# A change to a kernel

A Trainium2 kernel in raw Bass. Each change is traced through the code before it is run; then its result is given, and at the end why.

## The inputs

From the reference program:

~~~python
D_MODEL = 1024
BATCH = 1
SEQ = 512
DEPTH = 2
DEC_BATCH = 1
DEC_SEQ = 64
PAST_LEN = 512
CHUNK = 64
N_A_LAYERS = DEPTH // 2
N_B_LAYERS = DEPTH - N_A_LAYERS
M_HEADS = 8
M_DV = D_MODEL // M_HEADS
M_DK = M_DV // 2
M_IN = 2 * M_HEADS * M_DK + 2 * D_MODEL + 2 * M_HEADS
A_HEADS = 8
A_DH = D_MODEL // (2 * A_HEADS)
N_BUCKETS = 32
MAX_DISTANCE = 128
Q_BLOCK = 128
D_FF = -(-8 * D_MODEL // (3 * 256)) * 256
EPS = 1e-6
NEG_BIG = -1e30
kernel_name = 'yoco_mlstm_diffattn_stream_step'
_drawn_inputs = setup_inputs
def setup_inputs(seed: int = 0) -> dict:
    key = jax.random.key(seed)
    ks = jax.random.split(key, 40)
    def nrm(k, shape, scale):
        return jax.random.normal(k, shape, jnp.float32) * scale
    def gain(k, shape):
        return 1.0 + nrm(k, shape, 0.02)
    fan = D_MODEL ** -0.5
    b_in = nrm(ks[12], (N_A_LAYERS, M_HEADS), 0.1)
    b_f = jnp.linspace(3.0, 6.0, M_HEADS, dtype=jnp.float32)[None, :] + nrm(ks[13], (N_A_LAYERS, M_HEADS), 0.1)
    return {
        'x_prompt': nrm(ks[0], (BATCH, SEQ, D_MODEL), 1.0),
        'x_sample': nrm(ks[1], (DEC_BATCH, DEC_SEQ, D_MODEL), 1.0),
        'c_prompt': nrm(ks[2], (BATCH, D_MODEL), 1.0),
        'c_sample': nrm(ks[3], (DEC_BATCH, D_MODEL), 1.0),
        'state_mlstm_C': nrm(ks[4], (N_A_LAYERS, DEC_BATCH, M_HEADS, M_DK, M_DV), 0.1),
        'state_mlstm_n': nrm(ks[5], (N_A_LAYERS, DEC_BATCH, M_HEADS, M_DK), 0.1),
        'state_mlstm_m': jax.random.uniform(ks[6], (N_A_LAYERS, DEC_BATCH, M_HEADS), jnp.float32, 0.0, 2.0),
        'cache_k': nrm(ks[7], (DEC_BATCH, PAST_LEN, A_HEADS, 2, A_DH), 1.0),
        'cache_v': nrm(ks[8], (DEC_BATCH, PAST_LEN, A_HEADS, 2 * A_DH), 1.0),
        'ada_w': nrm(ks[9], (DEPTH, D_MODEL, 6 * D_MODEL), 0.5 * fan),
        'ada_b': nrm(ks[10], (DEPTH, 6 * D_MODEL), 0.02),
        'norm_g': gain(ks[11], (DEPTH, 2, D_MODEL)),
        'mlstm_w_in': nrm(ks[14], (N_A_LAYERS, D_MODEL, M_IN), fan),
        'mlstm_b_gates': jnp.concatenate([b_in, b_f], axis=-1),
        'mlstm_head_g': gain(ks[15], (N_A_LAYERS, M_HEADS, M_DV)),
        'mlstm_w_out': nrm(ks[16], (N_A_LAYERS, D_MODEL, D_MODEL), fan),
        'kv_norm_g': gain(ks[17], (D_MODEL,)),
        'w_k': nrm(ks[18], (D_MODEL, D_MODEL), fan),
        'w_v': nrm(ks[19], (D_MODEL, D_MODEL), fan),
        'k_norm_g': gain(ks[20], (A_DH,)),
        'attn_w_q': nrm(ks[21], (N_B_LAYERS, D_MODEL, D_MODEL), fan),
        'q_norm_g': gain(ks[22], (N_B_LAYERS, A_DH)),
        'attn_lambda': nrm(ks[23], (N_B_LAYERS, 4, A_DH), 0.1),
        'attn_head_g': gain(ks[24], (N_B_LAYERS, 2 * A_DH)),
        'attn_w_o': nrm(ks[25], (N_B_LAYERS, D_MODEL, D_MODEL), fan),
        'rel_bias': nrm(ks[26], (N_BUCKETS, A_HEADS), 0.5),
        'ffn_w_gate': nrm(ks[27], (DEPTH, D_MODEL, D_FF), fan),
        'ffn_w_up': nrm(ks[28], (DEPTH, D_MODEL, D_FF), fan),
        'ffn_w_down': nrm(ks[29], (DEPTH, D_FF, D_MODEL), D_FF ** -0.5),
    }
def setup_inputs(seed=0):
    import zlib
    import numpy as np
    out = dict(_drawn_inputs(seed))
    spreads = {}
    factors = {'mlstm_head_g': 8.0,
     'kv_norm_g': 2.85,
     'k_norm_g': 2.943,
     'q_norm_g': 8.0,
     'attn_head_g': 99.202,
     'cache_v': 35.438}
    for name, (base, spread) in spreads.items():
        noise = np.random.default_rng([zlib.crc32(name.encode()), seed]).standard_normal(out[name].shape)
        drawn = base * np.exp(spread * noise) if base else spread * noise
        out[name] = __import__('jax').numpy.asarray(drawn.astype(out[name].dtype))
    for name, factor in factors.items():
        out[name] = (out[name] * factor).astype(out[name].dtype)
    return out
~~~

## The kernel

This version passes the check below. Parts that the changes do not touch are left out, as marked.

~~~python
import math
from contextlib import ExitStack
import numpy as np
import concourse.bass as bass
from concourse import mybir
F32 = mybir.dt.float32
F32R = mybir.dt.float32r
ALU = mybir.AluOpType
ACT = mybir.ActivationFunctionType
AX = mybir.AxisListType
P = 128
D = 1024
# ... lines 13 to 18 left out
TT = 5
H = 8
# ... lines 21 to 33 left out
U_AK = U_FFN0 + 2 * FFN_HALF
U_AQ0, U_AV, U_AQ, U_AO = U_AK + 8, U_AK + 10, U_AK + 16, U_AK + 24
U_FFN1 = U_AK + 32
def down_units():
    return [f + hf * FFN_HALF + 2 * FH for f in (U_FFN0, U_FFN1) for hf in range(2)]
def is_down(u):
    return any(d <= u < d + KT for d in down_units())
def stream_index(u):
    d = sum(1 for v in range(u) if is_down(v))
    if is_down(u):
        return d
    moved = 8 if U_AQ0 <= u < U_AV else -2 if U_AV <= u < U_AQ + 2 else 0
    return u - d + moved
ADA_START = 16
ADA_QUADS = 48
C_ID, C_MEAN, C_BLK, C_HEAD, C_OHC, C_CAUSAL, C_SEL2, C_ONE = 0, 128, 256, 384, 512, 576, 704, 768
NCONST = 776
S_NG, S_KVG, S_MHG, S_KG, S_QG, S_AHG, S_BG, S_M0, S_LAM, S_ADAB = 0, 64, 80, 88, 89, 90, 91, 92, 93, 349
NSMALL = S_ADAB + 192
A_IN, A_HN, A_FFN0, A_KV, A_Q, A_O, A_FFN1 = range(7)
BUF = [0, 1, 0, 1, 0, 0, 1]
SHIFT = [0, 0, 1, 0, 1, 0, 1]
# ... lines 56 to 61 stand in the diff
class Steps:
    def __init__(self, eng, sem):
        self.eng, self.sem, self.n, self.turns = eng, sem, 0, 0
    def __call__(self, ins):
        ins.then_inc(self.sem, 1)
        self.n += 1
    def wait(self, but=0):
        self.eng.wait_ge(self.sem, self.turns + (self.n - but))
def loop(eng, count, body, steps=None, per_turn=0):
    if count == 1:
        body(0)
        return
    start = steps.n if steps else 0
    with eng.Fori(0, count) as i:
        if steps:
            steps.turns = i * per_turn
        body(i)
    if steps:
        assert steps.n - start == per_turn, (steps.n - start, per_turn)
        steps.n, steps.turns = start + per_turn * count, 0
def build(nc, x_in, cond, consts, small, oh_line, table, w_stream, w_down, ada_w, c0n_in, kcache, vcache,
          line_dram, y_out, cp_out, cs_out, m_out, k_out, vp_out, vs_out):
    with ExitStack() as ctx:
        sem = lambda name: ctx.enter_context(nc.semaphore(name))
        psum = ctx.enter_context(nc.psum_tensor("psum", [P, 8, 512], F32))
# ... lines 87 to 111 left out
        tmp = new("tmp", [P, 6, T])
# ... lines 113 to 132 left out
        kw = at("kw", [P, TT, H, DK], off + 8 * T * 4)
        vm = at("vm", [P, TT, H, 130], off + (8 * T + TT * H * DK) * 4)
        assert (8 * T + TT * H * (DK + 130)) * 4 <= 2 * FH * T * 4
# ... lines 136 to 154 left out
        v_sb = [at(f"v_sb{nh}", [P, TT, 512], values_at + nh * TT * 512 * 4) for nh in range(2)]
        qn_off = arena + (H * T + TT * D) * 4
# ... lines 157 to 205 left out
        v_tail = sem("v_tail")
# ... lines 207 to 226 left out
        ksq_ready, kms_ready, ky_ready, kz_ready, k_ready = (
            sem(n) for n in ("ksq_ready", "kms_ready", "ky_ready", "kz_ready", "k_ready"))
# ... lines 229 to 264 left out
        ssq, den5, z5, y5, t5, f5 = (tiny[:, c:c + TT] for c in (88, 93, 98, 103, 108, 113))
# ... lines 266 to 273 left out
        rcol = tiny[:, 120:125]
# ... lines 275 to 287 left out
        def wait_evac(eng, u0, i=0):
            if u0 // 2 > 0:
                eng.wait_ge(evac[u0 % 2], i + u0 // 2)
# ... lines 291 to 293 left out
        def _(sp):
# ... lines 295 to 304 left out
            def load_quad(q, parts):
# ... lines 306 to 309 left out
                for j in parts:
                    sp.dma_start(ada_quad[:, j].rearrange("p k c -> p (k c)"), ada_w[ADA_QUADS + 4 * q + j]).then_inc(quad_in, 16)
            def load_pairs(u0, pairs, ada0=None):
                def pair(i):
                    for j in range(2):
                        load_unit(u0 + j, i)
                        if ada0 is not None:
                            load_ada(ada0 + j, i)
# ... lines 318 to 390 left out
            def load_head(h):
# ... lines 392 to 396 left out
                elif h == 1:
                    sp.wait_ge(unit_done, U_AQ + 2)
# ... lines 399 to 406 left out
            for u in range(U_AK, U_AQ + 3):
# ... lines 408 to 419 left out
            for h in range(1, H):
                load_unit(U_AQ + 2 + h) if h < H - 2 else load_out(h - (H - 2))
                load_head(h)
                if h == 1:
                    sp.wait_ge(evac[1], (U_AQ + 2) // 2)
                    sp.wait_ge(v_tail, 4)
                    for nh in range(2):
                        c = slice(512 * nh, 512 * nh + 512)
                        sp.dma_start(vp_out[:, :, c], v_sb[nh][:, 0:4, :]).then_inc(kv_stored, 16)
                        sp.dma_start(vs_out[:, c], v_sb[nh][0:TS, 4, :]).then_inc(kv_stored, 16)
# ... lines 430 to 444 left out
        def _(pool):
            steps = Steps(pool, pool_step)
            def split_unit(u0, i=0, parts=None, used=None):
                s, n = u0 % 2, (FH if is_down(u0) else KT)
                src = raw[:, s, 0:n * P]
                hi, lo = ((parts or w_parts[s])[part][:, 0:n].rearrange("p k c -> p (k c)") for part in range(2))
# ... lines 451 to 453 left out
                elif u0 >= 2 and parts is None:
# ... lines 455 to 472 left out
            split_unit(2, parts=w_q1)
# ... lines 474 to 477 left out
            for h in range(-1, H):
                split_unit(U_AQ + 3 + h)
# ... lines 480 to 533 left out
        def _(pe):
            mm = pe.matmul
            def project(u0, i, parts, nk=KT, shift=0, ready=None, bank=None, k0=0, k1=None, weights=None):
# ... lines 537 to 542 left out
                for k in range(k0, nk if k1 is None else k1):
                    if ready:
                        pe.wait_ge(ready[0], ready[1] + k)
                    for n, (wp, ap) in enumerate(SPLIT3):
                        for half in range(2):
                            n_cols = HT + 2 * (half and shift)
                            last = mm(psum[:, b + half, 0:n_cols], weights[wp][:, k, :],
                                      parts[ap][:, k, half * HT:half * HT + n_cols],
                                      start=(k == 0 and n == 0), stop=(k == nk - 1 and n == 2))
                if k1 is None:
                    last.then_inc(unit_done, 1)
            def matvec(rows, w, done):
                for k in range(KT):
                    for j in range(4):
                        r = slice(32 * j, 32 * j + 32)
                        last = mm(by_unit(rows[r]), cs_col(k), w(k)[:, :, r], start=(k == 0), stop=(k == KT - 1))
                last.then_inc(done, 1)
            def modulate(p):
                for half in range(2):
                    pe.wait_ge(ada_in[half], 16 * (p + 1))
                matvec(pair_rows(p), lambda k: ada_ring[:, :, k, :], ada_mv)
            def modulate_four(q, i=0):
# ... lines 565 to 571 stand in the diff
                        u = u0 + 4 * nh + kp
                        s = u % 2
                        pe.wait_ge(lo_split, u + 1)
                        for kk in range(2):
# ... lines 576 to 590 stand in the diff
                            modulate(ada0 + 2 * nh + kp // 2)
                        if between is not None:
                            between(4 * nh + kp)
            def norm_sums(n):
                pe.wait_ge(acc_done, 8 * n + 8)
                for half in range(2):
                    last = mm(psum[:, 6 + half, 0:HT], mean_sq,
                              tmp[:, 1, half * HT:(half + 1) * HT], start=True, stop=True)
                last.then_inc(ms_ready, 1)
            pe.wait_ge(line_in, 32)
            for half in range(2):
                n = LINE // 2
                mm(psum[0:H, 2 + half, 0:n], tab_sb[:, :], oh_sb[:, half * n:(half + 1) * n],
                   start=True, stop=True).then_inc(line_mm, 1)
            pe.wait_ge(params_ready, 64)
            norm_sums(N_IN)
            def first_step(k):
                if k == 0:
                    pe.wait_ge(line_done, 2)
                for u in range(2):
                    project(u, 0, act[0], ready=(lo_ready[A_IN], 1), k0=k, k1=k + 1 if k < KT - 1 else None)
            def first_pair(g):
# ... lines 613 to 615 left out
                elif g == 2:
# ... lines 617 to 632 left out
            def columns():
                pe.wait_ge(floor_ready, 1)
                for r, c in ((R_A, 0), (R_FLOOR, 40)):
                    for tt in range(TT):
# ... lines 637 to 639 left out
                mm(psum[:, 6, 80:120], one_col[0:H].broadcast_to([H, P]), ends, start=True, stop=True)
                for h in range(H):
                    o, c = DK * (h % 2), 120 + 4 * (h // 2)
                    last = mm(psum[o:o + DK, 6, c:c + 4], ident[0:H, h:h + 1].broadcast_to([H, DK]), wend, start=True, stop=True)
                last.then_inc(acol_mm, 1)
            def turn_keys(tt):
                if tt >= TT:
# ... lines 647 to 658 left out
            project_values(U_V, A_IN, 0, ada0=4, between=turn_keys)
            pe.wait_ge(v_tail, 2)
            pe.wait_ge(vones, 1)
            pe.wait_ge(kw_ready, TT)
# ... lines 663 to 665 left out
            def core_scores(h):
# ... lines 667 to 669 left out
                for j in range(4):
                    mm(psum[:, 2, j * P:(j + 1) * P], k[:, j * P:(j + 1) * P], q[:, j * P:(j + 1) * P], start=True, stop=True)
                mm(psum[0:TS, 3, 0:TS], k[:, TP:T], q[:, TP:T], start=True, stop=True).then_inc(s_ready, 1)
            def core_state(p):
# ... lines 674 to 676 left out
                for j in range(TT):
                    n = P if j < 4 else TS
                    b, c = (3, TS + 129 * j) if j < 3 else (4, P + 129 * (j - 3))
                    for a in range(2):
                        last = mm(psum[a * DK:(a + 1) * DK, b, c:c + 129], kw[0:n, j, 2 * p + a, :], vm[0:n, j, 2 * p + a, 0:129],
                                  start=True, stop=True)
                last.then_inc(state_mm, 1)
            def core_values(h):
# ... lines 685 to 691 left out
                for j in range(TT):
                    n = P if j < 4 else TS
                    if j > 0:
                        mm(out_tile(j), qw[:, p, j * P:j * P + n], c_sb[j - 1][:, a, :] if j < 4 else c0n[:, p, a, :], start=True, stop=False)
                    last = mm(out_tile(j), pbuf[:, h % 2, j * P:j * P + n], vm[:, j, h, 0:129], start=(j == 0), stop=True)
# ... lines 697 to 741 left out
            def out_pair(hf, n):
# ... lines 743 to 745 left out
                def product(j, bank, stop=True):
                    g = 7 * n + j
                    pe.wait_ge(ring_lo, 28 * hf + g + 1)
                    for k in range(MK):
                        for i, (wp, ap) in enumerate(SPLIT3):
                            last = mm(psum[:, bank, 0:HT], w_ring[:, (g + 2) % 4, wp, k, :], mixed(j, ap, k),
                                      start=(k == 0 and i == 0), stop=(stop and k == MK - 1 and i == 2))
                    return last
                def last_tile(j, half, bank, start=False):
                    for i, (wp, ap) in enumerate(SPLIT3):
                        last = mm(psum[:, bank, 0:HT], w_last[j][:, wp, :], hid[ap][:, 2 * MK, half * HT:(half + 1) * HT],
# ... lines 757 to 760 left out
                elif n == 1:
# ... lines 762 to 826 left out
                        project(d + 3, i, hid, nk=FH)
                    loop(pe, KT // 2 - 1, down_pair)
            ffn(U_FFN0, A_FFN0, N_FFN0, 0)
            def head_sums(c0, i=0):
                pe.wait_ge(ksq_ready, i * 2 + (c0 + 1))
                if c0 > 0:
                    pe.wait_ge(ky_ready, i * 2 + c0)
                    pe.wait_ge(kz_ready, i * 2 + c0)
                else:
                    pe.wait_ge(rstd_ready, 3)
                for half in range(2):
                    last = mm(psum[:, 6 + half, 0:HT], cst[:, C_BLK:C_BLK + P], ksq[:, half * HT:(half + 1) * HT],
                              start=True, stop=True)
                last.then_inc(kms_ready, 1)
            def att_scores(g):
                h, qt = divmod(g, 5)
                if qt == 0:
                    pe.wait_ge(stream_in[h % 2], 80 * (h // 2 + 1))
# ... lines 845 to 852 stand in the diff
                    for c in range(2):
                        r = slice(DK * c, DK * c + DK)
                        last = mm(psum[:, b + c, 0:nk], q_sb[r, h % 2, qt * P:(qt + 1) * P], kt_sb[h][r, 0:nk], start=True, stop=True)
                else:
                    for c in range(2):
                        r = slice(DK * c, DK * c + DK)
                        q = q_sb[r, h % 2, TP:T]
                        mm(psum[r, b, 0:HT], q, kc_sb[h % 2][r, 0:HT], start=True, stop=True)
                        mm(psum[r, b + 1, 0:PAST - HT], q, kc_sb[h % 2][r, HT:PAST], start=True, stop=True)
                        last = mm(psum[r, b + 1, PAST - HT:HT], q, kt_sb[h][r, TP:T], start=True, stop=True)
                last.then_inc(sc_mm, 1)
            project(U_AK, 0, act[1], ready=(lo_ready[A_KV], 1))
            pe.wait_ge(ms_read, 2)
            pe.wait_ge(y0_ready, 2)
            pe.wait_ge(mod_ready, 4)
            norm_sums(N_KV)
            for tt in range(TT):
                t0 = min(tt * P, T - P)
                last = mm(psum[:, 4, tt:tt + 1], tmp[:, 1, t0:t0 + P], cst[:, C_MEAN:C_MEAN + 1], start=True, stop=True)
            last.then_inc(ms_ready, 1)
            project(U_AK + 1, 0, act[1])
            head_sums(0)
            def key_pair(i):
                project(U_AK + 2, i, act[1])
                head_sums(1, i)
                project(U_AK + 3, i, act[1])
                head_sums(2, i)
            loop(pe, 3, key_pair)
# ... lines 881 to 889 stand in the diff
                    pe.wait_ge(lo_split, u + 1)
                    if n == 2:
                        pe.wait_ge(kz_ready, H + 2)
                    else:
                        wait_evac(pe, u + 1)
                elif i0 == 24:
                    pe.wait_ge(q_half_read, n - 1)
                for i in range(i0, i1):
                    half, j = divmod(i, 3 * KT)
                    wp, ap = SPLIT3[j % 3]
                    n_cols = HT + 2 * half
                    last = mm(psum[:, 7, 0:n_cols], w_parts[u % 2][wp][:, j // 3, :],
                              act[0][ap][:, j // 3, half * HT:half * HT + n_cols], start=(j == 0), stop=(j == 3 * KT - 1))
                if i1 == 24:
                    last.then_inc(q_half_mm, 1)
                elif i1 == 48:
                    last.then_inc(unit_done, 1)
            def query_sums(n):
                pe.wait_ge(ksq_ready, H + n + 1)
                pe.wait_ge(kz_ready, H + n)
                if n >= 3:
                    pe.wait_ge(oz_ready, n - 2)
                mm(psum[:, 6, :], cst[:, C_BLK:C_BLK + P], ksq[:, 0:TP], start=True, stop=True)
            def query_sums_sample(n, late=False):
                if n >= 2:
                    pe.wait_ge(at_ready, 5 * n - 6 + late)
                mm(psum[:, 4, 384:448], cst[:, C_BLK:C_BLK + P], ksq[:, TP:T], start=True, stop=True).then_inc(kms_ready, 1)
            def att_turn(g):
                h, qt = divmod(g, 5)
# ... lines 919 to 924 stand in the diff
                    pe.wait_ge(o_out, h)
                elif qt == 2 and h >= 1:
                    pe.wait_ge(oz_ready, h)
                p = sc[:, g % 3]
                if qt < 4:
                    for kt in range(qt + 1):
                        last = pe.transpose(psum[:, 4, kt * P:(kt + 1) * P], p[:, kt * P:(kt + 1) * P], ident)
                else:
                    for kt in range(5):
                        n = P if kt < 4 else TS
                        last = mm(psum[0:n, 4, kt * DK:(kt + 1) * DK], p[:, kt * P:kt * P + n], selr[:, h % 2, :],
                                  start=True, stop=True)
                last.then_inc(at_mm, 1)
            def att_values(g):
                h, qt = divmod(g, 5)
                pe.wait_ge(at_ready, g + 1)
                if h >= 1:
                    pe.wait_ge(o_out, h)
                if qt == 4 and h + 2 < H:
                    pe.wait_ge(kz_ready, H + h + 3)
                if qt < 4:
                    for kt in range(qt + 1):
                        last = mm(psum[:, 5, qt * P:(qt + 1) * P], v_sb[h // 4][:, kt, h % 4 * P:(h % 4 + 1) * P],
                                  atr[:, g % 2, kt * P:(kt + 1) * P], start=(kt == 0), stop=(kt == qt))
                else:
                    for kt in range(5):
                        n = P if kt < 4 else TS
                        w = vc_sb[h % 2][:, kt, :] if kt < 4 else v_sb[h // 4][0:TS, 4, h % 4 * P:(h % 4 + 1) * P]
                        last = mm(psum[:, 4, 448:512], w, atr[0:n, g % 2, kt * DK:(kt + 1) * DK], start=(kt == 0), stop=(kt == 4))
                last.then_inc(av_done, 1)
            def att_sums(h):
                pe.wait_ge(osq_ready, h + 1)
                pe.wait_ge(kz_ready, min(2 * H, H + h + 3))
                if h >= 1:
                    pe.wait_ge(oz_ready, h)
                mm(psum[:, 6, :], mean_sq, tmp[:, 0, 0:TP], start=True, stop=True)
            def att_sums_sample(h, late=False):
                pe.wait_ge(o_out, h + 1)
                pe.wait_ge(at_ready, min(5 * H, 5 * h + 6 + late))
                mm(psum[:, 4, 448:512], mean_sq, tmp[:, 0, TP:T], start=True, stop=True).then_inc(oms_ready, 1)
            def out_part(f):
# ... lines 966 to 968 left out
                if f == 0:
                    pe.wait_ge(evac[(U_AQ + 7) % 2], (U_AQ + 7) // 2 + 1)
                    pe.wait_ge(lo_ready[A_O], 4)
                elif n < 3:
                    pe.wait_ge(o_half_read, f)
                elif c == 0:
                    pe.wait_ge(scored, 5 * H)
                for k in range(4):
                    for i, (wp, ap) in enumerate(SPLIT3):
                        last = mm(psum[:, 7 if n < 3 else c, 0:HT], w_parts[u % 2][wp][:, 4 * j + k, :],
                                  head_part(ap, k, half * HT, (half + 1) * HT),
                                  start=(k == 0 and i == 0), stop=(n < 3 and k == 3 and i == 2))
                if c == 3:
                    last.then_inc(unit_done, 1)
                elif n < 3:
                    last.then_inc(o_half_mm, 1)
            def out_tile(n, j, k, bank, start, last_k=False):
                u, part = U_AO + n, OUT_PARTS[n][1]
                for i, (wp, ap) in enumerate(SPLIT3):
                    for half in range(2):
                        last = mm(psum[:, bank + half, 0:HT], w_parts[u % 2][wp][:, 4 * j + k, :],
# ... lines 990 to 996 stand in the diff
                late = p >= H - 2
                if g == 0:
                    query_part(2, 0, 24)
                if g < 5 * H:
                    att_scores(g)
                if p == 0 and s >= 1:
                    if s < 3:
                        query_part(2, 12 * s + 12, 12 * s + 24)
                elif p + 2 < H and p >= 1:
                    query_part(p + 2, *((0, 8), (8, 16), (16, 24), (24, 36), (36, 48))[s])
                if s == 1 and p >= 1 and not late:
                    query_sums(p + 1)
                elif s == 2 and p >= 1:
                    att_values(g - 3)
                elif s == 3 and p >= 1 and not late:
                    att_sums(p - 1)
                if s == 1 and p >= 1 and not late:
                    query_sums_sample(p + 1)
                elif s == 3 and p >= 1 and not late:
# ... lines 1016 to 1023 left out
                elif s == 3 and late:
                    att_sums(p - 1)
                    att_sums_sample(p - 1, late=True)
                if g > 5 * H - 10:
                    out_part(next(parts))
            att_sums(H - 1)
            att_sums_sample(H - 1)
            for f in parts:
# ... lines 1032 to 1041 left out
            for n, banks in ((5, 4), (6, 0), (7, 4)):
                pe.wait_ge(lo_split, U_AO + n + 1)
                for j in range(2):
                    if n != 6:
                        pe.wait_ge(o_x, n - 4 + j)
                    for k in range(4):
                        last = out_tile(n, j, k, banks + 2 * j, n != 6 and k == 0, k == 3)
# ... lines 1049 to 1051 left out
        def _(sa):
# ... lines 1053 to 1066 left out
            def shift_hi(a, c):
                af(act[BUF[a]][0][:, :, T:TW], mod[:, c * KT:(c + 1) * KT, :], ACT.Copy).then_inc(hi_ready[a], 1)
            def scaled_hi(a, scale, m0, i=0):
                m = i * 2 + m0
                for g, c0, c1 in grp:
                    last = af(act[BUF[a]][0][:, m, c0:c1], x[:, m, c0:c1], ACT.Copy, scale=scale(m, g))
# ... lines 1073 to 1086 left out
            for m in range(KT):
                sa.wait_ge(xr_ready, m + 1)
                sa.wait_ge(mod_first, m + 1)
                for g, c0, c1 in grp:
                    last = af(xr[:, m, c0:c1], xr[:, m, c0:c1], ACT.Identity, scale=gain[:, 0, m, g:g + 1], bias=mod[:, m, g:g + 1])
                last.then_inc(xm_ready, 1)
                sa.wait_ge(xm_ready, m + 1)
                af(act[0][0][:, m, 0:T], xr[:, m, :], ACT.Copy).then_inc(hi_ready[A_IN], 1)
# ... lines 1095 to 1100 left out
            steps(af(row(R_T), row(R_T), ACT.Exp, scale=-1.0))
            steps.wait()
            af(row(R_T), row(R_T), ACT.Ln, bias=one_col[0:H]).then_inc(log_ready, 1)
            for m in range(8):
                u = U_Q + m
                sa.wait_ge(unit_done, u + 1)
                af(as2(qk[:, m, :]), halves(2 * (u % 2)), ACT.Copy, scale=1.0 if m < 4 else DK ** -0.5).then_inc(evac[u % 2], 1)
# ... lines 1108 to 1110 left out
                if m == 3:
                    sa.wait_ge(rows_ready, 1)
                    steps(af(row(R_W, P), row(R_W, P), ACT.Exp))
                    af(row(R_FLOOR), row(R_MU), ACT.Exp, scale=-1.0).then_inc(floor_ready, 1)
# ... lines 1115 to 1117 left out
            def mixer_values(nh):
                sa.wait_ge(unit_done, U_V + 4 * nh + 4)
                for tt in (0, 1, 4) if nh == 0 else (4, 0, 1):
                    r = slice(0, P) if tt < 4 else slice(TS, P)
                    n = P if tt < 4 else TS
                    last = af(vm[0:n, tt, 4 * nh:4 * nh + 4, 0:P], psum[r, tt, :].rearrange("p (h e) -> p h e", h=4), ACT.Copy)
                    if tt == 1:
                        last.then_inc(evac[0], 2)
                    elif tt == 4:
                        last.then_inc(v_tail, 1)
            def decay(g):
                sa.wait_ge(dec_masked, g + 1)
                for h in range(4 * g, 4 * g + 4):
                    for j in range(TT):
# ... lines 1132 to 1142 left out
            def core_squares(h):
                sa.wait_ge(den_read, h + 1)
                for j in range(TT):
# ... lines 1146 to 1152 left out
            def core_norm(h):
                sa.wait_ge(f_ready, h + 1)
                for j in range(3):
                    last = af(hn[j], psum[:, 6, 129 * j:129 * j + P], ACT.Copy, scale=f5[:, j:j + 1])
                last.then_inc(hn_act, 1)
            def gated_hi(h):
                sa.wait_ge(vn_ready, h + 1)
                af(act[1][0][:, h, 0:T], hv[:, :], ACT.Copy).then_inc(hi_ready[A_HN], 1)
# ... lines 1161 to 1186 left out
            def feed(u0, norm, feeds, ready=None):
                def pair(i):
                    for j in range(2):
# ... lines 1190 to 1194 left out
                        for a, scale in feeds:
                            scaled_hi(a, scale, j, i)
# ... lines 1197 to 1199 left out
            def hidden(c0, u0):
                def tile(i, first=False):
# ... lines 1202 to 1209 left out
                    af(hid[0][:, i, :], tmp[:, 5, :], ACT.Copy).then_inc(hhi_ready, 1)
                tile(0, first=c0 == 0)
                loop(sa, FH - 1, lambda i: tile(i + 1))
            def ring_part(hf, g):
# ... lines 1214 to 1221 left out
                af(w_ring[:, (g + 2) % 4, 0], w_block(d, name), ACT.Copy).then_inc(ring_hi, 1)
            def hidden_mixed(hf):
                c0, u0 = FH * (2 + hf), U_FFN1 + hf * FFN_HALF
                def tile(i, odd, between=()):
# ... lines 1226 to 1230 left out
                    for g in between:
# ... lines 1232 to 1234 left out
                    af(hid[0][:, i, :], tmp[:, 5 if odd else 1, :], ACT.Copy).then_inc(hhi_ready, 1)
                def two_tiles(i, between=()):
                    tile(i * 2 + 1, True)
                    for m, row_ in enumerate((0, 1)):
                        sa.wait_ge(mix_sum, i * 3 + (3 * MK * hf + 1 + 2 * m))
                        af(mix_hi[:, 2 * m:2 * m + 2, i, :], as2(tmp[:, row_, :]), ACT.Copy).then_inc(mix_hi_ready, 1)
                    tile(i * 2 + 2, False, between)
# ... lines 1242 to 1245 left out
                for g in range(7 * (KT // 2)):
                    n, j = divmod(g, 7)
                    if j == 0:
# ... lines 1249 to 1253 left out
                        af(tmp[:, 0, 0:HT], psum[:, (4, 7)[n % 2], 0:HT], ACT.Copy).then_inc(first_kept, 1)
# ... lines 1255 to 1265 left out
            feed(U_FFN0 + FFN_HALF + 2 * FH, N_KV, [(A_KV, kv_gain), (A_Q, gain_of(2))])
# ... lines 1267 to 1271 left out
                    for g, c0, c1 in grp:
                        steps(af(kq[:, c0:c1], kq[:, c0:c1], ACT.Identity, bias=shift_sb[:, c % 2, g:g + 1]))
                    steps.wait()
                if c >= 1:
                    sa.wait_ge(kms_ready, c)
                af(ksq[:, :], kq, ACT.Square).then_inc(ksq_ready, 1)
            def kq_guess(c):
                sa.wait_ge(kz_ready, c + 1)
                af(tmp[:, 3, :], tmp[:, 2, :], ACT.Abs_reciprocal_sqrt).then_inc(ky_ready, 1)
            norm_guess(N_KV)
            sa.wait_ge(ms_read, N_KV + 2)
            af(ycol, zcol, ACT.Abs_reciprocal_sqrt).then_inc(y0_ready, 1)
            for c in range(H + 2):
                if c >= 1:
                    kq_guess(c - 1)
                kq_square(c, U_AK + c)
            kq_guess(H + 1)
            def att_values_out(nh):
                sa.wait_ge(unit_done, U_AV + 4 * nh + 4)
# ... lines 1291 to 1297 stand in the diff
            sa.wait_ge(rcol_ready, 1)
            att_values_out(0)
            att_values_out(1)
            def query_z(n):
                sa.wait_ge(kms_ready, H + n + 1)
                sa.wait_ge(k_ready, H + n)
                af(zq[:, TP:T], psum[:, 4, 384:448], ACT.Identity, bias=EPSC)
                af(zq[:, 0:TP], psum[:, 6, :], ACT.Identity, bias=EPSC).then_inc(kz_ready, 1)
            def query_guess(n):
                sa.wait_ge(kz_ready, H + n + 1)
                steps(af(yq[:, :], zq[:, :], ACT.Ln))
                steps.wait()
                af(yq[:, :], yq[:, :], ACT.Exp, scale=-0.5).then_inc(ky_ready, 1)
            def att_exp(g):
                h, qt = divmod(g, 5)
                p = sc[:, g % 3]
                sa.wait_ge(scored, g + 1)
                if qt < 4:
                    for c in range(2):
# ... lines 1317 to 1321 left out
            def att_by_key(g):
# ... lines 1323 to 1327 left out
                last = af(atr[:, g % 2, 0:n], psum[:, 4, 0:n], ACT.Copy)
                if qt == 4:
                    last = af(atr[0:TS, g % 2, n:n + DK], psum[0:TS, 4, n:n + DK], ACT.Copy)
                last.then_inc(at_ready, 1)
            def out_sample(h):
# ... lines 1333 to 1335 left out
                af(tmp[:, 5, TP:T], psum[:, 4, 448:512], ACT.Copy)
            def out_prompt(h):
                af(tmp[:, 5, 0:TP], psum[:, 5, :], ACT.Copy).then_inc(o_out, 1)
# ... lines 1339 to 1342 left out
            def z_sample(h):
# ... lines 1344 to 1346 left out
                af(tmp[:, 1, TP:T], psum[:, 4, 448:512], ACT.Identity, bias=EPSC, scale=D / P)
            def z_prompt(h):
                af(tmp[:, 1, 0:TP], psum[:, 6, :], ACT.Identity, bias=EPSC, scale=D / P).then_inc(oz_ready, 1)
            def head_guess(h):
# ... lines 1351 to 1353 left out
                af(tmp[:, 2, :], tmp[:, 2, :], ACT.Exp, scale=-0.5).then_inc(oy_ready, 1)
            def head_hi(h):
                if h == 0:
                    sa.wait_ge(kv_stored, 192)
                elif h == 1:
                    sa.wait_ge(av_done, 20)
                elif h == 4:
                    sa.wait_ge(unit_done, U_AO)
                sa.wait_ge(ov_ready, h + 1)
                af(head_part(0, h), o_place[h][:, :], ACT.Copy, scale=ahg).then_inc(hi_ready[A_O], 1)
            sa.preload_act_table_set("natural_log_exp_and_others")
            hi_at = {(2, 2): 0, (4, 3): 1, (4, 4): 2, (5, 2): 3, (6, 2): 4, (7, 2): 5}
            for g in range(5 * H):
# ... lines 1367 to 1373 left out
                elif s == 2 and out:
                    out_sample(p - 1)
                elif s == 3 and out and not late:
# ... lines 1377 to 1380 left out
                elif s == 3 and late:
                    z_sample(p - 1)
                if s == 0 and p >= 1 and queries:
                    kq_square(H + p + 1, U_AQ + p + 1)
                elif s == 1 and queries:
                    query_guess(p + 1)
                elif s == 2 and out:
                    out_prompt(p - 1)
                elif s == 3 and out:
                    z_prompt(p - 1)
                elif s == 4 and out:
# ... lines 1392 to 1418 left out
        def _(ve):
# ... lines 1420 to 1422 left out
            tt_, ts_, stt = ve.tensor_tensor, ve.tensor_scalar, ve.scalar_tensor_tensor
# ... lines 1424 to 1454 left out
            def norm_rstd(n):
                ve.wait_ge(ms_ready, n + 1 + (n > N_KV))
                ts_(as2(tmp[:, 2, :]), halves(6), EPS, None, ALU.add).then_inc(ms_read, 1)
# ... lines 1458 to 1476 left out
            def scaled_lo(a, scale, m0, i=0):
                m = i * 2 + m0
                ve.wait_ge(hi_ready[a], i * 2 + (m0 + 1 + SHIFT[a]))
                for g, c0, c1 in grp:
                    last = stt(out=act[BUF[a]][1][:, m, c0:c1], in0=x[:, m, c0:c1], scalar=scale(m, g),
# ... lines 1482 to 1486 left out
            def residual(u0, c, norm=None, feeds=()):
                def pair(i):
                    for j in range(2):
# ... lines 1490 to 1498 left out
                        for a, scale in feeds:
                            scaled_lo(a, scale, j, i)
# ... lines 1501 to 1587 left out
            steps(ts_(row(R_NEG), row(R_MU), -1.0, None, ALU.mult))
            steps.wait()
            for j in range(1, 4):
                steps(ts_(row(R_W, j * P, (j + 1) * P), row(R_NEG, j * P, (j + 1) * P), row(R_NEG, j * P - 1, j * P), None, ALU.subtract))
            steps(ts_(row(R_W, TP), row(R_NEG, TP), sml[0:H, S_M0:S_M0 + 1], None, ALU.add))
            steps.wait()
            tt_(row(R_MU), row(R_MU), row(R_B), ALU.add).then_inc(rows_ready, 1)
            def mixer_values(nh):
                ve.wait_ge(unit_done, U_V + 4 * nh + 4)
                for tt in (2, 3) if nh == 0 else (3, 2):
                    last = ve.tensor_copy(vm[:, tt, 4 * nh:4 * nh + 4, 0:P], psum[:, tt, :].rearrange("p (h e) -> p h e", h=4))
# ... lines 1599 to 1604 left out
            steps(ts_(qgs, sml[:, S_QG:S_QG + 1], DK ** -0.5, None, ALU.mult))
            steps(ts_(ahg, sml[:, S_AHG:S_AHG + 1], 1.0 - LAM_INIT, None, ALU.mult))
# ... lines 1607 to 1612 left out
            steps(ts_(ends[:, 4], ident[0:H, 0:H], row(R_NEG, T - 1), None, ALU.mult))
# ... lines 1614 to 1620 left out
            steps(ts_(floor[:, 0:4], f_by_t[:, 0:4], 1e18, None, ALU.min))
            steps(ts_(floor[0:TS, 4], f_by_t[0:TS, 4], 1e18, None, ALU.min))
# ... lines 1623 to 1646 left out
            for tt in range(3, TT):
# ... lines 1648 to 1651 left out
            def core_den(h):
# ... lines 1653 to 1667 left out
                ts_(z5, z5, 1e-36, None, ALU.max).then_inc(z_ready, 1)
# ... lines 1669 to 1671 left out
            def core_norm(h):
                ve.wait_ge(f_ready, h + 1)
                ts_(hn[3], psum[:, 7, 0:P], f5[:, 3:4], None, ALU.mult)
                ts_(hn[4], psum[0:TS, 7, 129:129 + P], f5[0:TS, 4:5], None, ALU.mult).then_inc(hn_dve, 1)
# ... lines 1676 to 1742 left out
            residual(U_FFN0 + FFN_HALF + 2 * FH, GATE_B, N_KV, [(A_KV, kv_gain), (A_Q, gain_of(2))])
            def kq_raw(c, u):
                s = u % 2
                ve.wait_ge(unit_done, u + 1)
                if c >= 2:
                    ve.wait_ge(k_ready, c - 1)
                if c >= H:
                    ve.tensor_copy(shift_sb[:, c % 2, :], psum[:, 2 * s + 1, HT:HT + 2])
                tt_(as2(kf[:, c % 2, :]), halves(2 * s), as2(rstd[:, :]), ALU.mult).then_inc(evac[s], 1)
            def kq_mean(c):
                ve.wait_ge(kms_ready, c + 1)
                if 1 <= c <= H:
                    ve.wait_ge(k_ready, c)
                elif c > H:
                    steps.wait()
                ts_(as2(tmp[:, 2, :]), halves(6), EPS, None, ALU.add).then_inc(kz_ready, 1)
            def kq_finish(c):
                ve.wait_ge(kz_ready, c + 1)
                ve.wait_ge(ky_ready, c + 1)
                root = tmp[:, 0 if c == H else 5, :]
                steps(newton(tmp[:, 3, :], tmp[:, 2, :], tmp[:, 4, :], root))
                if c < H:
                    kq_scale(c, root)
            def kq_scale(c, root):
                steps.wait()
                dst, g = (kt_sb[c][:, :], sml[:, S_KG:S_KG + 1]) if c < H else (q_sb[:, (c - H) % 2, :], qgs)
                stt(out=dst, in0=kf[:, c % 2, :], scalar=g, in1=root, op0=ALU.mult, op1=ALU.mult).then_inc(k_ready, 1)
            def att_score(g):
# ... lines 1771 to 1777 left out
                    ve.wait_ge(at_mm, g - 2)
                if qt < 4:
                    nk = (qt + 1) * P
                    for c in range(2):
                        steps(ve.tensor_tensor_reduce(p[:, c * 512:c * 512 + nk], psum[:, b + c, 0:nk],
                                                      bias_p[h % 2][:, 512 - nk:512], 1.0, -3e38, ALU.add, ALU.max,
                                                      mx[:, g % 3, c:c + 1]))
                    n = 2
                else:
                    steps(ve.tensor_tensor_reduce(as2(p[:, 0:T]), halves(b), as2(bias_s[:, h % 2, :]), 1.0, -3e38,
                                                  ALU.add, ALU.max, mx[:, g % 3, 0:1]))
                    n = 1
                steps.wait()
                ts_(nmx[:, g % 3, 0:n], mx[:, g % 3, 0:n], -1.0, None, ALU.mult).then_inc(scored, 1)
            norm_rstd(N_KV)
            kq_raw(0, U_AK)
            ve.wait_ge(ms_ready, N_KV + 2)
            ts_(zcol, psum[:, 4, 0:TT], EPS, None, ALU.add).then_inc(ms_read, 1)
            ve.wait_ge(ms_read, N_KV + 2)
# ... lines 1797 to 1815 stand in the diff
                    ve.wait_ge(k_ready, H + 1)
                tt_(kf[:, n % 2, 0:HT], psum[:, 7, 0:HT], rstd[:, 0:HT], ALU.mult).then_inc(q_half_read, 1)
            def query_second(n):
                u = U_AQ + n
                ve.wait_ge(unit_done, u + 1)
                ve.tensor_copy(shift_sb[:, n % 2, :], psum[:, 7, HT:HT + 2])
                tt_(kf[:, n % 2, HT:T], psum[:, 7, 0:HT], rstd[:, HT:T], ALU.mult).then_inc(evac[u % 2], 1)
            def query_newton(n):
                ve.wait_ge(kz_ready, H + n + 1)
                ve.wait_ge(ky_ready, H + n + 1)
                steps(tt_(tq[:, :], yq[:, :], yq[:, :], ALU.mult))
                steps.wait()
                steps(stt(out=tq[:, :], in0=tq[:, :], scalar=-0.5, in1=zq[:, :], op0=ALU.mult, op1=ALU.mult))
            def query_finish(n):
                steps.wait()
                steps(stt(out=yq[:, :], in0=tq[:, :], scalar=1.5, in1=yq[:, :], op0=ALU.add, op1=ALU.mult))
                steps.wait()
                stt(out=q_sb[:, n % 2, :], in0=kf[:, n % 2, :], scalar=qgs, in1=yq[:, :],
                    op0=ALU.mult, op1=ALU.mult).then_inc(k_ready, 1)
            def att_weight(g):
# ... lines 1836 to 1841 left out
                if qt < 4:
                    nk = (qt + 1) * P
                    steps(ts_(p[:, 512:512 + nk], p[:, 512:512 + nk], r[:, 1:2], LAMC, ALU.mult, ALU.mult))
# ... lines 1845 to 1847 left out
                else:
                    ts_(selr[:, h % 2, :], cst[:, C_SEL2:C_SEL2 + DK], r[:, 0:1], VEC, ALU.mult, ALU.mult).then_inc(weighted, 1)
# ... lines 1850 to 1878 left out
                        last.then_inc(o_x, 1)
                        if m in (4, 5):
                            ve.wait_ge(o_x, m + 1)
                            ve.sem_inc(evac[m - 4], 4)
                    if m > 0:
                        ve.wait_ge(o_x, m)
                        scaled_lo(A_FFN1, gain_of(3), m - 1)
                        acc_tile(N_FFN1, m - 1)
            lo_at = {(2, 4): 0, (5, 0): 1, (5, 1): 2, (6, 0): 3, (7, 0): 4, (7, 4): 5}
            for g in range(5 * H + 1):
                p, s = divmod(g, 5)
                if g < 5 * H:
                    att_score(g)
                if g > 5 * H - 9:
                    part_to_x(g - (5 * H - 8))
                if g >= 1:
                    att_weight(g - 1)
                if s == (2 if p else 0) and p + 2 < H:
# ... lines 1897 to 1903 stand in the diff
                if (p, s) in lo_at:
                    head_lo(lo_at[p, s])
            part_to_x(9)
            part_to_x(10)
            head_lo(H - 2)
            part_to_x(11)
            z, y, t, o = (tmp[:, n, :] for n in (1, 2, 3, 5))
            ve.wait_ge(oy_ready, H)
            ve.wait_ge(oz_ready, H)
            ve.wait_ge(ov_ready, H - 1)
            steps(newton(y, z, t, t))
            steps.wait()
            tt_(o_place[H - 1][:, :], t, o, ALU.mult).then_inc(ov_ready, 1)
            ve.wait_ge(ov_ready, H)
            head_lo(H - 1)
            shift_lo(A_FFN1, LAYER + SH_B)
            acc_clear(4)
            out_residual()
# ... lines 1922 to 1977 left out
            def residual_pairs(hf):
# ... lines 1979 to 1995 left out
                for g in range(7 * (KT // 2)):
# ... lines 1997 to 2009 left out
                    elif j == 3:
# ... lines 2011 to 2014 left out
                    elif j == 4:
                        add(third, b1, own)
                    elif j == 5:
# ... lines 2018 to 2024 left out
                    elif j == 6:
# ... lines 2026 to 2126 left out
~~~

## The check

Each version is built for the chip and then run in the instruction-level simulator with its race detector on. The run must end, and the outputs must be finite and agree with the reference within bounds. A version can fail by a data race, a semaphore race, a deadlock, NaN or inf, wrong values, a read of memory that it has not written, or a refusal by the build. The simulator fills memory that was never written with NaN and refuses most reads of bytes that still belong to an earlier tile.

## Change 1, to the kernel above

~~~diff
--- before.py
+++ after.py
@@ -56,6 +56,7 @@
 N_IN, N_FFN0, N_KV, N_FFN1 = range(4)
 GATE_A, SH_B, GATE_B, LAYER = 2, 3, 5, 6
 SPLIT3 = ((0, 0), (0, 1), (1, 0))
+V_BANKS = ((4, 5, 2, 3, 0), (1, 6, 4, 5, 0))
 OUT_PARTS = ((0, 0), (1, 0), (3, 0), (2, 0), (0, 1), (1, 1), (2, 1), (3, 1))
 PRODUCTS = ("A11", "A12", "A22", "S2", "S1", "S3", "S4")
 SUM_NO = {"S1": 1, "S2": 2, "S3": 3, "S4": 4}
@@ -565,7 +566,7 @@
                 pe.wait_ge(quad_in, i * 64 + 64 * (q + 1))
                 pe.wait_ge(quad_free, i + (q + 1))
                 matvec(quad_rows, lambda k: ada_quad[:, :, k, :], quad_mv)
-            def project_values(u0, a, tails, ada0=None, between=None):
+            def project_values(u0, a, tails, ada0=None, between=None, free=None, banks=(range(TT), range(TT))):
                 parts = act[BUF[a]]
                 for nh in range(2):
                     for kp in range(4):
@@ -576,15 +577,17 @@
                             k = 2 * kp + kk
                             for tt in range(TT):
                                 t0 = min(tt * P, T - P)
-                                if k == 0 and tt == 0:
+                                if k == 0 and free:
+                                    free(nh, tt)
+                                elif k == 0 and tt == 0:
                                     wait_evac(pe, u0 + 4 * nh + (u0 % 2))
-                                if k == 0 and tt == 2:
+                                elif k == 0 and tt == 2:
                                     wait_evac(pe, u0 + 4 * nh + 1 - (u0 % 2))
-                                if k == 0 and tt == 4 and tails + nh > 0:
+                                elif k == 0 and tt == 4 and tails + nh > 0:
                                     pe.wait_ge(v_tail, tails + nh)
                                 for n, (wp, ap) in enumerate(SPLIT3):
                                     w = w_parts[s][wp][:, 4 * kk:4 * kk + 4].rearrange("p k c -> p (k c)")
-                                    last = mm(psum[:, tt, :], parts[ap][:, k, t0:t0 + P], w,
+                                    last = mm(psum[:, banks[nh][tt], :], parts[ap][:, k, t0:t0 + P], w,
                                               start=(k == 0 and n == 0), stop=(k == KT - 1 and n == 2))
                         last.then_inc(unit_done, 1)
                         if ada0 is not None and kp % 2 == 1:
@@ -845,8 +848,10 @@
                     pe.wait_ge(k_ready, H + h + 1)
                 if g >= 2:
                     pe.wait_ge(scored, g - 1)
+                elif g == 0:
+                    wait_evac(pe, U_AV + 4)
                 else:
-                    wait_evac(pe, U_AQ + 2 + g)
+                    pe.wait_ge(v_tail, 4)
                 b = 2 * ((g + 1) % 2)
                 if qt < 4:
                     nk = (qt + 1) * P
@@ -881,9 +886,19 @@
             project(U_AQ0, 0, act[0], shift=1, ready=(lo_ready[A_Q], 2))
             head_sums(H - 1)
             project(U_AQ0 + 1, 0, act[0], shift=1)
-            head_sums(H)
             pe.wait_ge(rcol_ready, 1)
-            project_values(U_AV, A_KV, 2, between=lambda n: head_sums(H + 1) if n == 0 else None)
+            def values_free(nh, tt):
+                if (nh, tt) == (0, 2):
+                    wait_evac(pe, U_AV)
+                elif (nh, tt) == (0, 4):
+                    wait_evac(pe, U_AV + 1)
+                elif (nh, tt) == (1, 1):
+                    pe.wait_ge(kz_ready, H + 2)
+                elif (nh, tt) == (1, 2):
+                    wait_evac(pe, U_AV + 5)
+                elif (nh, tt) == (1, 4):
+                    pe.wait_ge(v_tail, 3)
+            project_values(U_AV, A_KV, 2, between=lambda n: head_sums(H + n) if n < 2 else None, free=values_free, banks=V_BANKS)
             def query_part(n, i0, i1):
                 u = U_AQ + n
                 if i0 == 0:
@@ -919,6 +934,8 @@
                 pe.wait_ge(weighted, g + 1)
                 if g >= 1:
                     pe.wait_ge(at_ready, g)
+                else:
+                    wait_evac(pe, U_AQ + 2)
                 if qt == 0 and h + 1 < H:
                     pe.wait_ge(kz_ready, H + h + 2)
                 elif qt == 1 and h >= 1:
@@ -990,7 +1007,6 @@
                                   head_part(ap, 4 * part + k, half * HT, (half + 1) * HT),
                                   start=(start and i == 0), stop=(last_k and i == 2))
                 return last
-            pe.wait_ge(v_tail, 4)
             parts = iter(range(16))
             for g in range(5 * H + 3):
                 p, s = divmod(g, 5)
@@ -1291,7 +1307,7 @@
                 for tt in (0, 1, 4):
                     r = slice(0, P) if tt < 4 else slice(TS, P)
                     n = P if tt < 4 else TS
-                    last = af(v_sb[nh][0:n, tt, :], psum[r, tt, :], ACT.Copy, scale=rcol[r, tt:tt + 1])
+                    last = af(v_sb[nh][0:n, tt, :], psum[r, V_BANKS[nh][tt], :], ACT.Copy, scale=rcol[r, tt:tt + 1])
                     if tt == 1:
                         last.then_inc(evac[0], 2)
                 last.then_inc(v_tail, 1)
@@ -1797,19 +1813,22 @@
             ve.wait_ge(y0_ready, N_KV + 2)
             newton(ycol, zcol, tcol, rcol).then_inc(rcol_ready, 1)
             ve.wait_ge(rcol_ready, 1)
-            for c in range(1, H + 2):
+            for c in range(1, H + 1):
                 kq_mean(c - 1)
                 kq_raw(c, U_AK + c)
                 kq_finish(c - 1)
+            kq_raw(H + 1, U_AQ0 + 1)
+            kq_mean(H)
+            kq_finish(H)
             kq_mean(H + 1)
             kq_finish(H + 1)
             for nh in range(2):
                 ve.wait_ge(unit_done, U_AV + 4 * nh + 4)
+                if nh == 1:
+                    kq_scale(H, tmp[:, 0, :])
                 for tt in (2, 3):
-                    last = ts_(v_sb[nh][:, tt, :], psum[:, tt, :], rcol[:, tt:tt + 1], None, ALU.mult)
+                    last = ts_(v_sb[nh][:, tt, :], psum[:, V_BANKS[nh][tt], :], rcol[:, tt:tt + 1], None, ALU.mult)
                 last.then_inc(evac[1], 2)
-            kq_scale(H, tmp[:, 0, :])
-            kq_scale(H + 1, tmp[:, 5, :])
             def query_first(n):
                 ve.wait_ge(q_half_mm, n - 1)
                 if n == 2:
@@ -1897,7 +1916,9 @@
                     query_first(p + 2)
                 elif s == 4 and p + 2 < H:
                     query_second(p + 2)
-                if s == 2 and 1 <= p < H - 1:
+                if g == 2:
+                    kq_scale(H + 1, tmp[:, 5, :])
+                elif s == 2 and 1 <= p < H - 1:
                     query_newton(p + 1)
                 elif s == 3 and 1 <= p < H - 1:
                     query_finish(p + 1)
~~~

### Trace

1. Hunks in order.
 - `V_BANKS` names the PSUM bank of each value tile: (4,5,2,3,0), then (1,6,4,5,0).
 - `project_values` gains `free` and `banks`, and its three waits become an `elif` chain.
 - `att_scores` has new waits for g=0 (evac) and g=1 (`v_tail`).
 - `head_sums(H)` moves after value step 0 and `head_sums(H + 1)` after step 1. `values_free` replaces the waits.
 - `att_turn(0)` gains an evac wait, and `pe.wait_ge(v_tail, 4)` before the loop goes.
 - ACT and VE read `V_BANKS[nh][tt]`.
 - On VE, `kq_raw(9)` comes before `kq_mean(8)`, `kq_scale(8)` sits before the second values, and `kq_scale(9)` runs at g=2.

2. The parity of U_AV decides what `wait_evac` waits for. `split_unit(2, parts=w_q1)` marks unit 2 as the second query, so U_Q appears to be 1. Groups of eight units and even FFN halves then keep U_AK odd. The old `wait_evac(pe, U_AQ + 2 + g)` guarded bank `b = 2` at g=0, and `kq_raw` ties bank 2 to odd units, which agrees. The constants are left out, but both lines point to odd. So U_AK, U_AQ0, U_AV and U_AQ are odd: U_AQ0 uses banks 2,3 and U_AQ0+1 uses banks 0,1.

3. `project_values` with `free=None` (the mLSTM call): the old tests at tt 0, 2, 4 were exclusive, so the `elif` chain is the same. The default banks `range(TT)` index to tt.

4. First half, nh=0.
 - tt=0, bank 4: the last reader was `zcol` on VE. PE waits `rcol_ready` 1, which follows `ms_read` and the newton, so the bank is free.
 - tt=1, bank 5: no line shown in the key phase uses it. Earlier users lie before FFN0, whose data the KV norm consumed. The lines for pair and quad rows are left out; the `mod_ready` 4 wait precedes this.
 - tt=2, bank 2: `wait_evac(pe, U_AV)` is evac[1] >= U_AV//2, which counts the odd units below U_AV, U_AQ0 included. tt=3 follows.
 - tt=4, bank 0: `wait_evac(pe, U_AV + 1)` is evac[0] >= (U_AV+1)/2, which includes U_AQ0+1.

5. Can that last wait deadlock? It needs `kq_raw(9)`, which PE reaches before `head_sums(8)`. VE now runs `kq_raw(9)` after `kq_finish(7)` and before `kq_mean(8)`. It waits for unit_done U_AQ0+2 and k_ready 8. k_ready 8 needs kms_ready 8 from `head_sums(7)`, which PE issued between the two query units. No cycle; the old VE order would have stalled, since `kq_mean(8)` needs the later `head_sums(8)`.

6. Sums. After kp=0, `head_sums(8)` waits ksq 9, ky 8, kz 8. ACT gives ksq 9 from `kq_square(8)`, which needs only raw 8. Then `kq_mean(8)` gives kz 9, `kq_guess(8)` ky 9 and `kq_square(9)` ksq 10. `head_sums(9)` after kp=1 waits ksq 10, ky 9, kz 9. ACT reaches `att_values_out(0)` only after `kq_guess(9)`, which needs kms 10, issued by PE at step 1, before unit U_AV+3 ends. Banks 6,7 are rewritten only after the previous mean has read them (kz 8, kz 9).

7. VE scratch after the reorder. `kq_raw(9)` writes kf[:,1], whose last use was key 7, and k_ready 8 is waited. `kq_mean(8)` waits k_ready 8 before it overwrites tmp 2. `kq_mean(9)` does `steps.wait()`, so newton 8 has finished with tmp 2 and 4 and its root is in tmp 0. `kq_finish(9)` puts its root in tmp 5. The two roots do not collide.

8. Second half, nh=1.
 - tt=0, bank 1: is the missing wait a hole? PE already passed evac[0] at (0,4), which came after `kq_raw(9)` read banks 0,1. Nothing wrote bank 1 since.
 - tt=1, bank 6: kz_ready 10 is `kq_mean(9)`, the last read of 6,7.
 - tt=2, bank 4: U_AV+5 is even, so evac[0] >= (U_AV+5)/2, two above step 4's value; those two are ACT's `then_inc(evac[0], 2)` at tt=1, after it read banks 4 and 5 in order (the Trainium skill makes ScalarE strict FIFO). tt=3, bank 5, is covered by the same wait.
 - tt=4, bank 0: v_tail 3 is ACT's first-half tail read.

9. Readers: ACT takes tt 0,1,4 and VE tt 2,3 through the same table, so the bank that PE wrote is the bank read. All are PSUM sources into SBUF and legal.

10. `kq_scale(8)` between the halves: VE waits unit_done U_AV+8, then `steps.wait()`, then writes q_sb[:,0] and raises k_ready to 9. kf[:,0] is next overwritten by `query_first(2)`, later on VE and behind k_ready 9.

11. Attention start.
 - g=0: b=2. `wait_evac(pe, U_AV + 4)` is evac[1] >= (U_AV+4)//2, met only by VE's first-half +2 after it read banks 2,3. The second half did not touch those banks.
 - g=1: b=0. v_tail 4 follows ACT's reads of bank 1 (tt=0), 6 (tt=1) and 0 (tt=4).
 - Bank 7 for `query_part(2, 0, 24)` has kz_ready 10.
 - Bank 6 is next written by `query_sums` at g=6, after v_tail 4.

12. Banks 4 and 5 hold tt 2,3 of the second half. `att_turn(0)` writes bank 4 after `wait_evac(pe, U_AQ + 2)`, evac[1] >= (U_AQ+2)//2, which includes VE's second +2. `att_values(0)` waits at_ready 1, so it comes after that turn. Does the removed v_tail wait leave v_sb unguarded? ACT's parts are covered by the g=1 wait and VE's by the evac wait in `att_turn(0)`. The SP stores keep both of their own waits.

13. `kq_scale(9)` at g=2: does kf[:,1] or tmp 5 get overwritten first? `query_first(3)` runs at g=7, behind q_half_mm 2, which PE reaches only after `att_scores(5)` waited k_ready 10. `out_sample` and `out_prompt` write tmp 5 only once head 0's values are done; its sample product is issued at PE g=7, past the same wait. `query_z(2)` waits k_ready 10 itself. Aliases of sc, atr and zq are in left-out lines and cannot be checked.

14. Deadlock at that delay: PE needs k_ready 10 first at g=5, and VE reaches g=2 on scores 0 to 2 only. The `elif` change drops nothing, since g=2 has p=0.

15. Semaphore identity: evac[1] is raised by VE alone here. evac[0] gets ACT's +2 only after unit_done U_AV+4, which PE issues after the wait at (0,4). No wait can be met by a wrong increment.

16. Forecast: no fault appears. The riskiest access is the second-half write of bank 4 by PE, closed by `wait_evac(pe, U_AV + 5)`. The remaining doubt is unseen aliasing around the delayed `kq_scale(H + 1, ...)` and the unseen unit constants. A pass is expected.

Verdict before the run: it passes the check (chance of passing: 88 in 100).

### Result

The version passed the check. It also gave the right result on a Trainium2 chip.

## Why change 1 passed

A near version deadlocked:

~~~text
DeadlockException: Deadlock detected!
simulate(): machine quiescent with 43 timeline(s) still parked — deadlock:
  core 0 I-12272: parked on SemWait { wait: SyncWait { sync_type: semaphore, id: 202, ant_name: Some("kms_ready"), wait_mode: sem_ge_imm, wait_value: Some(9), wait_reg: None }, receive_overhead_ns: 11 }
  core 0 I-585: parked on SemWait { wait: SyncWait { sync_type: semaphore, id: 136, ant_name: Some("lo_split"), wait_mode: sem_ge_imm, wait_value: Some(106), wait_reg: None }, receive_overhead_ns: 0 }
[cut]
~~~

From that version to this one:

~~~diff
--- before.py
+++ after.py
@@ -1814,8 +1814,11 @@
             newton(ycol, zcol, tcol, rcol).then_inc(rcol_ready, 1)
             ve.wait_ge(rcol_ready, 1)
-            for c in range(1, H + 2):
+            for c in range(1, H + 1):
                 kq_mean(c - 1)
                 kq_raw(c, U_AK + c)
                 kq_finish(c - 1)
+            kq_raw(H + 1, U_AQ0 + 1)
+            kq_mean(H)
+            kq_finish(H)
             kq_mean(H + 1)
             kq_finish(H + 1)
~~~

The rule comes from the code: PE and VE each run in issue order, so a wait must not stand ahead of the work that lets the other engine meet it.

The change moves `head_sums(H)` into the value projection, behind value step 0. Inside that step PE must first pass `wait_evac(pe, U_AV + 1)` at `(nh, tt) == (0, 4)`, and that count includes the evacuation of U_AQ0+1, which only `kq_raw(H + 1, U_AQ0 + 1)` on VE makes.

In the near version the loop `range(1, H + 2)` runs `kq_mean(8)` before `kq_raw(9)`. `kq_mean(8)` waits for `kms_ready` 9, which `head_sums(8)` raises. PE cannot reach that call before `kq_raw(9)` frees banks 0 and 1. The message shows exactly a `kms_ready` wait for 9. The other printed wait, `lo_split` 106, is likely downstream; the message is cut and names no pair.

This version puts `kq_raw(H + 1, U_AQ0 + 1)` ahead of `kq_mean(H)`. That raw step needs only finished units and `k_ready` 8, whose sums PE issued between the two query units, so PE passes and raises `kms_ready` 9. In the kernel before the change `head_sums(H)` stood ahead of `project_values`, which protected the old order.

The trace in hindsight. The forecast was right, and step 5 decided it: it gives the cycle that the near version met, "the old VE order would have stalled".

Step 6 says `kq_square(8)` "needs only raw 8"; the code also has `sa.wait_ge(kms_ready, c)` with c = 8, and it follows `kq_guess(7)`. PE has issued `head_sums(7)` by then, so the close stands.

Step 14 says VE reaches g=2 "on scores 0 to 2 only"; VE also runs `query_first(2)` at g=0 and `att_weight` 0 and 1 first. None of these needs `k_ready` 10.

Step 2's parity is inferred from left-out constants; step 4's bank 5 and step 13's aliases also rest on left-out lines. For the tested run the pass settles them.

To carry over. When a producer call is moved behind a bank-free wait on one in-order engine, check that the consumer engine frees that bank before it waits for the moved call's result.
